# A change to a kernel

A Trainium2 kernel in raw Bass. Each change is traced through the code before it is run; then its result is given, and at the end why.

## The inputs

From the reference program:

~~~python
D_MODEL = 1024
BATCH = 1
SEQ = 2048
DEPTH = 2
DEC_BATCH = 8
DEC_SEQ = 4
PAST_LEN = 2048
PAGE_SIZE = 128
N_EVEN = (DEPTH + 1) // 2
N_ODD = DEPTH // 2
POOL_WINDOWS = (2, 4, 8, 16)
N_POOL_GROUPS = len(POOL_WINDOWS)
POOL_WIDTH = D_MODEL // 2
POOL_GROUP = POOL_WIDTH // N_POOL_GROUPS
POOL_BUF = max(POOL_WINDOWS) - 1
SB_HEADS = 8
SB_HEAD_DIM = (D_MODEL // 2) // SB_HEADS
SB_WIDTH = SB_HEADS * SB_HEAD_DIM
SB_BIAS_INIT = -8.0
Q_BLOCK = 128
EVEN_MIX = POOL_WIDTH + SB_WIDTH
EVEN_IN = POOL_WIDTH + 3 * SB_WIDTH + EVEN_MIX
DN_HEADS = 8
DN_KEY_DIM = 128
DN_VAL_DIM = 128
DN_QK = DN_HEADS * DN_KEY_DIM
DN_V = DN_HEADS * DN_VAL_DIM
DN_CONV_DIM = 2 * DN_QK + DN_V
CONV_WIDTH = 4
DN_CHUNK = 64
ODD_IN = DN_CONV_DIM + DN_V + 2 * DN_HEADS
NORM_EPS = 1e-6
kernel_name = 'pool_stickbreak_gdn_hybrid_step'
f32 = jnp.float32
~~~

The reference program's inputs, by name, type and shape:

~~~text
x_prompt: float32 [1, 2048, 1024]
x_sample: float32 [8, 4, 1024]
cache_pool: float32 [1, 8, 15, 512]
cache_k: float32 [1, 160, 128, 8, 64]
cache_v: float32 [1, 160, 128, 8, 64]
state_conv: float32 [1, 8, 3, 3072]
state_delta: float32 [1, 8, 8, 128, 128]
page_table: int32 [8, 16]
norm_even: float32 [1, 1024]
w_in_even: float32 [1, 1024, 3072]
w_pool: float32 [1, 4, 128, 128]
pool_scale: float32 [1, 512]
q_norm: float32 [1, 64]
k_norm: float32 [1, 64]
sb_bias: float32 [1, 8]
w_out_even: float32 [1, 1024, 1024]
norm_odd: float32 [1, 1024]
w_in_odd: float32 [1, 1024, 4112]
conv_w: float32 [1, 4, 3072]
a_log: float32 [1, 8]
dt_bias: float32 [1, 8]
o_norm: float32 [1, 128]
w_out_odd: float32 [1, 1024, 1024]
~~~

## The kernel

This version passes the check below. Parts that the changes do not touch are left out, as marked.

~~~python
import itertools
from contextlib import ExitStack
import numpy as np
import concourse.bass as bass
import concourse.mybir as mybir
F32 = mybir.dt.float32
F32R = mybir.dt.float32r
BF16 = mybir.dt.bfloat16
I32 = mybir.dt.int32
ALU = mybir.AluOpType
ACT = mybir.ActivationFunctionType
AX = mybir.AxisListType
P = 128
DM = 1024
KC = DM // P
SEQ = 2048
NT = SEQ // P
DB, DS = 8, 4
NS = DB * DS
PAST = 2048
# ... lines 21 to 23 left out
H0, HD = 8, 64
# ... lines 25 to 28 left out
H1, D1 = 8, 128
QK = H1 * D1
CONV = 3 * QK
CW = 4
# ... lines 33 to 59 left out
    at, parts = {}, []
# ... lines 61 to 63 left out
        at[name] = (n, n + a.shape[1])
# ... lines 65 to 68 left out
    for dst, src in pairs:
        eng.dma_start(dst, src, allow_slow_non_contiguous=True).then_inc(sem, 16)
# ... lines 71 to 74 left out
class Stage:
    def __init__(self, nc, tag):
        self.nc, self.tag, self.ctx = nc, tag, ExitStack()
        self.sems = []
# ... lines 79 to 85 left out
    def sb(self, name, shape, dt=F32):
        return self.ctx.enter_context(self.nc.sbuf_tensor(f"{self.tag}_{name}", shape, dt))
    def ps(self, name, shape=(P, 512)):
        return self.ctx.enter_context(self.nc.psum_tensor(f"{self.tag}_ps_{name}", list(shape), F32))
    def sem(self, name):
        self.sems.append(self.nc.alloc_semaphore(name=f"{self.tag}_{name}"))
        return self.sems[-1]
    def block(self):
        return self.ctx.enter_context(self.nc.Block())
class AheadB:
    def __init__(self, nc, io, cat):
        def at(name, shape, offset, dt=F32):
            return nc.alloc_sbuf_tensor_at(f"B_{name}", shape, dt, offset=offset)
        self.KB, self.CW = 4, 4 * P
        self.SMALL, self.V, self.QK = 179872, 181824, 206720
        self.QK_END = self.QK + 3 * 3 * self.CW * 4
        self.ident, self.mask_f = at("ident", [P, P], self.SMALL), at("mask_f", [P, P], self.SMALL + 512)
# ... lines 103 to 110 left out
        self.s_in, self.s_cast, self.s_v, self.s_gate = (nc.alloc_semaphore(name=f"B_{n}") for n in (
            "loaded", "cast", "v_in0", "last_gate_stored"))
        self.s_qk = [nc.alloc_semaphore(name=f"B_chunk_in{i}") for i in range(2)]
        self.sems = [self.s_in, self.s_cast, self.s_v, self.s_gate] + self.s_qk
    def load_qk(self, eng, io, dst, pr, c, hh, s):
        cols = slice(c * self.CW, (c + 1) * self.CW)
        rows = slice(64 * hh, 64 * hh + 64)
        eng.dma_start(dst[64:128, :, :].bitcast(F32), io["turned"][rows, pr, 0:3, cols]).then_inc(s, 16)
        eng.dma_start(dst[0:64, 0, :].bitcast(F32), io["turned"][rows, pr, 3, cols]).then_inc(s, 16)
        eng.dma_start(dst[0:64, 1:3, :].bitcast(F32), io["turned"][rows, pr, 1:3, cols]).then_inc(s, 16)
# ... lines 121 to 128 left out
def stage_a(nc, io, cat, ahead):
    with Stage(nc, "A") as st:
        sb, ps, sem = st.sb, st.ps, st.sem
        NTT = NT + 1
        TOK = SEQ + NS
        NB = 5
        BT = TOK // NB
        LP = SEQ - (NB - 1) * BT
        RING, SRING = 12, 3
# ... lines 138 to 141 left out
        STRIPS = [(kind, g) for g in range(NG) for kind in "ug"] + [("g", g) for g in range(NG, 2 * NG)]
        NST = len(STRIPS)
# ... lines 144 to 146 left out
        ident = sb("ident", [P, P])
# ... lines 148 to 150 left out
        half = sb("half", [P, H0])
# ... lines 152 to 157 left out
        with ExitStack() as early:
            def tmp(name, shape, dt=F32):
                return early.enter_context(nc.sbuf_tensor(f"A_{name}", shape, dt))
# ... lines 161 to 178 left out
        s_w = [sem(f"w_in{k}") for k in range(2)]
        s_w0 = [sem(f"w_first{k}") for k in range(KC)]
        s_whi, s_wlo, s_free = sem("w_hi"), sem("w_lo"), sem("w_chunk_used")
# ... lines 182 to 200 left out
        block = st.block()
# ... lines 202 to 204 left out
        def rows_of(t):
            return NS if t == NT else P
# ... lines 207 to 327 left out
        def _(pe):
# ... lines 329 to 374 left out
            def mix(g, n):
# ... lines 376 to 384 left out
            def strip(s):
                kind, g = STRIPS[s]
                if kind == "u":
                    turn_hist(g)
                pe.wait_ge(s_slo, s + 1)
                hi, lo = strip_w(s)
                for n in range(NB):
                    if s > 0:
                        pe.wait_ge(s_yev[n], s)
                    elif n == 0:
                        pe.wait_ge(s_xlo, 2 * NTT)
                    elif n >= 2:
                        pe.wait_ge(s_ev, ITEMS)
                    dst, cols = p_y[n][:, 0:BT], slice(n * BT, (n + 1) * BT)
                    for k in range(KC):
                        pe.matmul(dst, hi[:, k, :], xT_hi[:, k, cols], start=(k == 0), stop=False)
                        pe.matmul(dst, hi[:, k, :], xT_lo[:, k, cols], start=False, stop=False)
                        mm = pe.matmul(dst, lo[:, k, :], xT_hi[:, k, cols], start=False, stop=(k == KC - 1))
                    mm.then_inc(s_y[n], 1)
                    if 2 <= s <= 2 * NG and s % 2 == 0:
                        mix(s // 2 - 1, n)
                if kind == "g" and g < NG:
                    turn_rows(g)
# ... lines 408 to 421 left out
        def _(act):
# ... lines 423 to 443 left out
            def w_hi(n):
# ... lines 445 to 513 left out
        def _(dve):
# ... lines 515 to 521 left out
            def w_lo(n):
# ... lines 523 to 649 left out
        def _(pool):
            pool.memset(half[:, :], -0.5).then_inc(s_half, 1)
            pool.wait_ge(s_half, 1)
            def norm(t):
                m, slot = rows_of(t), slice(t % 2, t % 2 + 1)
                pool.wait_ge(s_ss, t + 1)
                pool.tensor_scalar(ms[0:m, slot], ss[0:m, slot], 1.0 / DM, EPS, ALU.mult, ALU.add).then_inc(s_ms, 1)
# ... lines 657 to 659 left out
                pool.tensor_tensor(rstd[0:m, slot], ms[0:m, slot], half[0:m, 0:1], ALU.pow).then_inc(s_rs, 1)
            def head_norm(i):
# ... lines 662 to 667 left out
                pool.tensor_tensor(hr[0:m, :], hms[0:m, :], half[0:m, :], ALU.pow).then_inc(s_hr, 1)
# ... lines 669 to 679 left out
class Ahead:
    def __init__(self, nc, io, cat, ctx):
        def sb(name, shape, dt=F32):
            return ctx.enter_context(nc.sbuf_tensor(f"C_{name}", shape, dt))
# ... lines 684 to 691 left out
        self.xn = sb("xn", [P, DM])
        self.pg_held = sb("pg_held", [P, self.HELD, W0])
        self.table = sb("table", [1, DB * NPG], I32)
        self.ident, self.row_head = sb("ident", [P, P]), sb("row_head", [P, P])
        self.mask_new, self.to_token = (sb(n, [P, self.GROUPS * NS]) for n in ("mask_new", "to_token"))
        self.own_head = sb("own_head", [P, W0])
        self.bias_h = sb("bias_h", [H0, 1])
        self.qT2, self.k_new2 = (sb(n, [P, 2, 4, NS]) for n in ("qT2", "k_new2"))
        self.v_new = sb("v_new", [NS, W0])
        self.loads = [(self.qT2[:, 0, :, :], io["turned"][:, :, 3, NT * P:NT * P + NS]),
# ... lines 702 to 706 left out
                      (self.ident[:, :], const("ident")), (self.row_head[:, :], const("row_head")),
                      (self.mask_new[:, :], const("mask_new")), (self.own_head[:, :], const("own_head")),
# ... lines 709 to 715 stand in the diff
            eng.dma_start(self.pg_held[:, n, :], io["cache_k"][0, bass.ds(phys, 1), :, :, :].rearrange(
                "o p h d -> p (o h d)")).then_inc(self.s_page[n], 16)
    def w_raw(self, k):
        if k < 4:
            return self.aT[:, :, :, :].rearrange("p g j i -> p (g j i)")[:, k * DM:(k + 1) * DM]
        if k < 6:
            return self.left[:, (k - 4) * DM:(k - 3) * DM]
        return self.own[:, :, :].rearrange("p g n -> p (g n)") if k == 6 else self.xn[:, :]
def stage_b(nc, io, cat, early, ahead):
    with Stage(nc, "B") as st:
        sb, ps, sem = st.sb, st.ps, st.sem
        KB = 4
        CW_ = KB * P
        PAIRS, CHUNKS, CRING = H0 // 2, NT // KB, 6
        Z, A, LT, LA = 4, 4, 3, 4
        ident, ident_b, mask, bias, one, warm = early.ident, early.ident_b, early.mask, early.bias, early.one, early.warm
        def skip(to):
            sb(f"up_to_{to}", [P, (to - nc.sbuf_base) // 4])
# ... lines 734 to 738 left out
        skip(early.V + KB * W0 * 4)
        take = sb("take", [P, A, CW_])
        a = sb("a", [P, A, CW_])
        skip(early.QK_END)
# ... lines 743 to 746 left out
        s_set, s_cast = sem("set"), early.s_cast
        st.sems += early.sems
        s_qk = early.s_qk + [sem(f"chunk_in{i}") for i in range(2, CRING)]
# ... lines 750 to 756 stand in the diff
            n = 2 * slot + hh
            return early.qk[n] if n < 3 else qk_ring[:, n - 3, :, :]
        def v_of(t):
            return early.v[:, t, :] if t < KB else v_rest[:, t - KB, :]
        units = [(pr, t, j, hh) for pr in range(PAIRS) for t in range(NT) for j in range(t // KB + 1) for hh in range(2)]
# ... lines 762 to 787 left out
        def load_qk(eng, pr, c, hh):
            slot = (pr * CHUNKS + c) % CRING
            early.load_qk(eng, io, qk(slot, hh), pr, c, hh, s_qk[slot])
        @block.sync
        def _(sp):
            def chunk(pr, c):
                g = pr * CHUNKS + c
                if g >= CRING:
                    old = g - CRING
                    last = first_of[old // CHUNKS + 1, 0] if old // CHUNKS + 1 < PAIRS else N
                    sp.wait_ge(s_z, last)
                for hh in range(2):
                    load_qk(sp, pr, c, hh)
# ... lines 801 to 807 stand in the diff
                    half = pr * CHUNKS + c
                    if half < 2:
                        chunk(1, half)
                    if half == 2:
                        sp.dma_start(ahead.table[:, :], io["page_table"].rearrange("b n -> (b n)").unsqueeze(0)).then_inc(
                            ahead.s_table, 16)
                        load_all(sp, ahead.s_in, ahead.loads)
                    if half == 3:
                        for k in range(KC):
                            sp.dma_start(ahead.w_raw(k), io["w_out_even"][0, k * P:(k + 1) * P, :]).then_inc(ahead.s_w, 16)
# ... lines 818 to 823 stand in the diff
                        chunk(pr + 1, 2)
                        chunk(pr + 1, 3)
# ... lines 826 to 833 stand in the diff
            pe.wait_ge(early.s_in, 16 * len(early.loads))
            pe.wait_ge(s_cast, 3)
            def score(n):
                pr, t, j, hh = units[n]
                if j == 0 and hh == 0 and t % KB == 0:
                    g = pr * CHUNKS + t // KB
# ... lines 840 to 844 left out
                q = qk((pr * CHUNKS + t // KB) % CRING, hh)[:, 0, t % KB * P:(t % KB + 1) * P]
# ... lines 846 to 857 left out
            def turn(n):
                pr, t, j, hh = units[n]
                lo, hi = keys(t, j)
                pe.wait_ge(s_a, n + 1)
# ... lines 862 to 866 left out
            def times_v(m):
                pr, t, j, _ = units[2 * m]
                lo, hi = keys(t, j)
                half = pr * CHUNKS + t // KB
# ... lines 871 to 874 left out
                if half >= 2 and j == 0 and t % KB == 0:
                    pe.wait_ge(s_o, half - 1)
                cols = slice(t % KB * P, (t % KB + 1) * P)
                for q in range(hi - lo):
                    for hh in range(2):
                        h = 2 * pr + hh
                        mm = pe.matmul(p_o[half % 2][hh * HD:(hh + 1) * HD, cols], v_of(lo + q)[:, h * HD:(h + 1) * HD],
# ... lines 882 to 884 left out
            for m in range(N // 2 + LA):
# ... lines 886 to 890 left out
                        turn(2 * (m - LT) + hh)
                if m >= LA:
# ... lines 893 to 899 stand in the diff
                pr, t, j, hh = units[n]
# ... lines 901 to 903 left out
                if n >= A:
                    act.wait_ge(s_a, n - A + 1)
# ... lines 906 to 925 left out
        def _(dve):
            dve.wait_ge(s_set, 3)
            def scan(n):
# ... lines 929 to 936 left out
                if over is not None:
                    dve.wait_ge(s_a, over + 1)
# ... lines 939 to 949 left out
            def out(m):
                pr, t, j, hh = units[2 * m]
                if j == t // KB and t % KB == KB - 1:
                    dve.wait_ge(s_av, m + 1)
                    half = pr * CHUNKS + t // KB
                    if half >= 2:
                        dve.wait_ge(s_oo[half % 2], 16 * (half // 2))
                    dve.tensor_copy(o_sb[:, half % 2, :], p_o[half % 2][:, :]).then_inc(s_o, 1)
# ... lines 958 to 967 left out
        def _(pool):
# ... lines 969 to 971 left out
            for n, (pr, t, j, hh) in enumerate(units):
# ... lines 973 to 975 left out
                if pr == 2 and t == j == hh == 0:
                    pool.wait_ge(ahead.s_table, 16)
# ... lines 978 to 980 left out
                if n == 0:
                    pool.wait_ge(early.s_gate, 16 * NG)
                if n >= A:
                    pool.wait_ge(s_at, n - A + 1)
                pool.tensor_tensor(a[:, n % A, 0:w], take[:, n % A, 0:w], buf[:, hh, at + 1:at + 1 + w],
                                   ALU.mult).then_inc(s_a, 1)
class AheadD:
    def __init__(self, nc, io, cat):
        def at(name, shape, offset, dt=F32):
# ... lines 990 to 996 stand in the diff
        self.w_hi = at("w_hi", [P, 2, KC, P], self.W + 2 * slot, F32R)
# ... lines 998 to 1005 stand in the diff
                                          for n in ("w_in", "xT_in", "h1_stored"))
        self.sems = [self.s_in, self.s_xhi, self.s_xlo, self.s_wg, self.s_whi, self.s_wlo, self.s_xo]
        self.sems += self.s_w + self.s_xt + self.s_ho
    def load_w(self, eng, io, c, slot):
        eng.dma_start(self.w_raw[:, slot, :, :], io["w_in_odd"].rearrange("o (k p) n -> p (o k) n", p=P)[
            :, :, bass.ds(c * P, P)]).then_inc(self.s_w[slot], 16)
# ... lines 1012 to 1016 left out
    def split_lo(self, dve, n):
        dve.wait_ge(self.s_xhi, n + 1)
        dve.tensor_tensor(self.x_lo[n][:, :, :], self.x_lo[n][:, :, :].bitcast(F32), self.x_hi[n][:, :, :].bitcast(F32),
                          ALU.subtract).then_inc(self.s_xlo, 1)
def stage_c(nc, io, cat, ahead, late):
    with Stage(nc, "C") as st:
        sb, ps, sem = st.sb, st.ps, st.sem
# ... lines 1024 to 1033 stand in the diff
        xT = sb("xT", [P, KC, P])
        aT, left, own, xn, table, ident, mask_new, own_head, to_token, row_head = (
# ... lines 1036 to 1045 left out
        p_t, p_y, p_k = ([ps(f"{n}{i}") for i in range(2)] for n in ("t", "y", "k"))
        p_z, p_o = ps("z"), ps("o")
# ... lines 1048 to 1055 stand in the diff
        s_h, s_ss, s_ms, s_rs = (sem(n) for n in ("h1_ready", "squares", "mean_square", "rstd"))
        s_ho, s_xo = late.s_ho, late.s_xo
        s_xn, s_ht, s_xr = (sem(n) for n in ("normed", "h1_turned", "xT_ready"))
        s_page = ahead.s_page + [sem(f"page_in{i}") for i in range(HELD, RING)]
# ... lines 1060 to 1062 left out
        s_keep, s_take, s_scan, s_a = (sem(n) for n in ("keep", "take", "scanned", "weighed"))
        s_av, s_own, s_tok, s_out = (sem(n) for n in ("page_summed", "own_kept", "by_token", "o_written"))
        block = st.block()
        KG = GROUPS * NPG
        CHUNKS = [(PAST, NK)] + [(c * W0, (c + 1) * W0) for c in range(PAST // W0 - 1, -1, -1)]
        NCH = len(CHUNKS)
# ... lines 1069 to 1109 left out
        def load_page(eng, n):
# ... lines 1111 to 1118 left out
            eng.dma_start(pg(n), io[f"cache_{kind}"][0, bass.ds(phys, 1), :, :, :].rearrange("o p h d -> p (o h d)")).then_inc(
                s_page[n % RING], 16)
# ... lines 1121 to 1128 left out
        def tile(t):
            return {NT - 1: NT, NT: NT - 1}.get(t, t)
        def rows_of(t):
            return NS if tile(t) == NT else P
        SAMPLE = NT - 1
# ... lines 1134 to 1143 stand in the diff
                else:
                    sp.dma_start(h1[:, t % 2, :], io["x_prompt"][0, tile(t) * P:(tile(t) + 1) * P, :]).then_inc(s_x[t % 2], 16)
            def store_xT(t):
                m, at = rows_of(t), tile(t) * P
                sp.wait_ge(s_xr, t * 2 + 2)
                sp.dma_start(io["xT"][:, :, at:at + m], xT[:, :, 0:m]).then_inc(s_xo, 16)
            def store_h1(t):
                m = rows_of(t)
                sp.wait_ge(s_h, t * 2 + 2)
                sp.dma_start(io["h1"][tile(t), 0:m, :], h1[0:m, t % 2, :]).then_inc(s_ho[t % 2], 16)
            def next_x(t):
# ... lines 1155 to 1161 stand in the diff
            load_x(1)
            next_group(sp, 0, 0)
            p = 1
            for j in range(NT - 1):
                for i in range(4):
# ... lines 1167 to 1169 left out
                    if i == 0:
                        sp.wait_ge(s_mlo, 2 * j + 2)
                        sp.wait_ge(s_mhi, 2 * j + 1)
                        load_mix(j + 2)
# ... lines 1174 to 1180 left out
            sp.dma_start(late.g_odd[:, :], io["norm_odd"].rearrange("o (k p) -> p (o k)", p=P),
                         allow_slow_non_contiguous=True).then_inc(late.s_in, 16)
            sp.dma_start(late.ident[:, :], io["consts"][:, cat["ident"][0]:cat["ident"][1]]).then_inc(late.s_in, 16)
            late.load_w(sp, io, 0, 0)
            for n in range(late.FIRST):
                sp.wait_ge(s_xo, 16 * -(-(n + 1) * late.BT // P))
# ... lines 1187 to 1435 left out
        def _(dve):
# ... lines 1437 to 1472 left out
            def sample_work(p):
# ... lines 1474 to 1482 left out
                if chain(p) is not None:
# ... lines 1484 to 1492 left out
                    dve.tensor_tensor(xs[:, g, lo:hi], xs[:, g, lo:hi], left[:, lo + 1:hi + 1], ALU.mult).then_inc(s_a, 1)
# ... lines 1494 to 1508 left out
            def split_w(ks):
                for k in ks:
                    dve.wait_ge(s_whi, k + 1)
                    dve.tensor_tensor(w_lo[:, k, :], ahead.w_raw(k), w_hi[:, k, :].bitcast(F32), ALU.subtract).then_inc(s_wlo, 1)
# ... lines 1513 to 1518 left out
            for j in range(NT - 1):
                for i in range(4):
# ... lines 1521 to 1531 left out
                    if i == 2 and j == NT - 2:
                        dve.wait_ge(s_tok, 1)
                        dve.tensor_copy(o_new[:, :, :], p_z[:, 0:H0 // 2 * NS].rearrange("p (q n) -> p q n", n=NS)).then_inc(
                            s_out, 1)
                        dve.wait_ge(s_out, 1)
                        gate_o(SAMPLE)
                    if i == 3:
                        m_lo(j + 1)
            residual(SAMPLE - 1, 1)
            gate_o(NT)
            m_lo(NT)
            for n in range(2):
                residual(SAMPLE, n)
            dve.wait_ge(late.s_in, 32)
            dve.wait_ge(late.s_w[0], 16)
            dve.tensor_tensor(late.w_raw[:, 0, :, :], late.w_raw[:, 0, :, :],
                              late.g_odd[:, :].unsqueeze(2).to_broadcast([P, KC, P]), ALU.mult).then_inc(late.s_wg, 1)
            dve.wait_ge(late.s_wg, 1)
            dve.tensor_copy(late.w_hi[:, 0, :, :], late.w_raw[:, 0, :, :]).then_inc(late.s_whi, 1)
# ... lines 1551 to 1559 stand in the diff
            pool.memset(left[:, NK:NK + 1], 1.0).then_inc(s_set, 1)
            pool.memset(half[:, :], -0.5).then_inc(s_half, 1)
            pool.wait_ge(s_half, 1)
            load_group(pool, 1, 1)
            def norm(t):
                m = rows_of(t)
                pool.wait_ge(s_ss, t + 1)
                pool.tensor_scalar(ms[0:m, :], ss[0:m, :], 1.0 / DM, EPS, ALU.mult, ALU.add).then_inc(s_ms, 1)
                pool.wait_ge(s_ms, t + 1)
                at_least(pool, s_xn, t)
                pool.tensor_tensor(rstd[0:m, :], ms[0:m, :], half[0:m, :], ALU.pow).then_inc(s_rs, 1)
# ... lines 1571 to 1579 left out
            for t in range(SAMPLE - 1, NT + 1):
                norm(t)
def stage_d(nc, io, cat, gd, late, ahead):
    with Stage(nc, "D") as st:
        sb, ps, sem = st.sb, st.ps, st.sem
        NB, BT, TOK, FIRST = late.NB, late.BT, late.TOK, late.FIRST
        LP = SEQ - (NB - 1) * BT
        NCV = CONV // P
        NST = NCV + H1
# ... lines 1589 to 1603 stand in the diff
            x_lo.append(sb(f"x_lo{n}", [P, KC, BT], F32R))
        ba = sb("ba", [2 * H1, TOK])
        p_y = [ps(f"y{i}") for i in range(NB)]
        p_r = ps("r")
        s_in, s_set, s_pre, s_prc = sem("loaded"), sem("set"), sem("small_turned"), sem("small_out")
        s_xt = late.s_xt + [sem(f"xT_in{i}") for i in range(FIRST, NB)]
        s_w, s_xhi, s_xlo, s_wg, s_whi, s_wlo = late.s_w, late.s_xhi, late.s_xlo, late.s_wg, late.s_whi, late.s_wlo
        st.sems += late.sems
# ... lines 1612 to 1614 left out
        s_o = [sem("stored"), ahead.s_strip]
        s_rs, s_last = sem("rows_stored"), sem("last_rows")
        block = st.block()
        STEPS = 2 * CW
        BA = NCV + 2
        ZS = [c if c < BA else c + 1 for c in range(NST)]
# ... lines 1621 to 1623 left out
        s_v, s_a, s_p = sem("vector_step"), sem("scalar_step"), sem("sums")
        s_rt, s_rc, s_gs = sem("grow_turned"), sem("grow_copied"), sem("grow_stored")
        at = itertools.accumulate([0] + [P] * 4 + [DB, H1, H1, 2 * T * H1] + [T * H1] * 5 + [DB * H1, P])
        room = [ext[:, 0, a:b] for a, b in itertools.pairwise(at)]
        tri, tri_samp, last_samp, ones, own, rate, dt, bt, y_, e_, sp_, g_, gap, gb, grow = room
# ... lines 1629 to 1640 left out
        def _(sp):
            conv = early_rows(ba, ahead)
            state = io["state_conv"].rearrange("o b r c -> (o b r) c")
            for n in range(FIRST, NB):
                sp.wait_ge(late.s_xo, 16 * min(NT + 1, -(-(n + 1) * BT // P)))
                if n == NB - 1:
                    for i in range(2):
                        sp.wait_ge(late.s_ho[i], 16 * (NT // 2 + 1 - i))
                late.load_x(sp, io, x_lo[n][:, :, :], n, s_xt[n])
            sp.dma_start(conv[0], io["conv_w"][0, :, 0:SEQ]).then_inc(s_in, 16)
            sp.dma_start(conv[1], io["conv_w"][0, :, SEQ:CONV]).then_inc(s_in, 16)
            sp.dma_start(out[0:HB, 0, 0:SEQ], state[:, 0:SEQ]).then_inc(s_in, 16)
            sp.dma_start(out[0:HB, 1, 0:CONV - SEQ], state[:, SEQ:CONV]).then_inc(s_in, 16)
# ... lines 1654 to 1660 left out
            def body(c, slot, nth, more=True):
# ... lines 1662 to 1669 left out
                sp.dma_start(io["strips"][bass.ds(c, 1), :, :].rearrange("o p n -> p (o n)"),
# ... lines 1671 to 1676 left out
            def load_late(q):
                sp.wait_ge(s_wlo, q - 1)
                if q == BA:
                    sp.dma_start(w_raw[:, q % 2, :, 0:2 * H1], io["w_in_odd"].rearrange("o (k p) n -> p (o k) n", p=P)[
                        :, :, ODD_IN - 2 * H1:ODD_IN]).then_inc(s_w[q % 2], 16)
                else:
# ... lines 1683 to 1688 stand in the diff
                    load_late(q + 2)
                body(c, c % 2, c // 2, more=False)
# ... lines 1691 to 1694 left out
                if c == NST - 2:
                    sp.wait_ge(s_rc, 1)
                    sp.dma_start(io["grow"], grow).then_inc(s_gs, 16)
            sp.wait_ge(s_gs, 16)
            sp.wait_ge(s_o[0], 16 * NST // 2)
            sp.wait_ge(s_rs, 32 * NCV)
        @block.tensor
        def _(pe):
            def turn_small():
                conv = early_rows(ba, ahead)
                pe.wait_ge(s_in, 16 * 4)
                pe.wait_ge(late.s_in, 32)
                for c in range(NCV):
                    half, at = divmod(c * P, SEQ)
                    mm = pe.transpose(p_r[:, c * CW:(c + 1) * CW], conv[half][:, at:at + P], ident[0:CW, 0:CW])
                mm.then_inc(s_pre, 1)
                for c in range(NCV):
                    half, at = divmod(c * P, SEQ)
# ... lines 1713 to 1859 left out
        def _(dve):
# ... lines 1861 to 1927 left out
            def softplus():
# ... lines 1929 to 1938 left out
                dve.wait_ge(s_a, 5)
# ... lines 1940 to 1945 left out
                dve.tensor_tensor(gb.rearrange("p (b h) -> p b h", h=H1), g3[:, NT, :].unsqueeze(1).to_broadcast([P, DB, H1]),
                                  own.unsqueeze(2).to_broadcast([P, DB, H1]), ALU.mult).then_inc(s_v, 1)
# ... lines 1948 to 1953 left out
            def grow_out():
                dve.wait_ge(s_rt, 1)
                dve.tensor_copy(grow, p_r[:, 2 * H1 * T:2 * H1 * T + P]).then_inc(s_rc, 1)
# ... lines 1957 to 1971 left out
def stage_e(nc, io, cat, gd, early, ahead):
    with Stage(nc, "E") as st:
        sb, ps, sem = st.sb, st.ps, st.sem
        U = 4
# ... lines 1976 to 1978 left out
        NB = P // BK
        SW = 4
        LA, LB, LV = 8, 1, 1
        KR, TR, LR = 10, 9, 8
        NL = 3
        HF = P // 2
# ... lines 1985 to 1999 stand in the diff
        ln = sb("ln", [P, LR, U, P])
# ... lines 2001 to 2005 left out
        uf = sb("uf", [P, 2, U, P])
# ... lines 2007 to 2014 stand in the diff
        ssk, ssq, sso = (sb(n, [P, NW, U]) for n in ("ssk", "ssq", "sso"))
        rk, nbr, nb2, brk, kf, rq, rq2, fo = (sb(n, [P, NW, U]) for n in ("rk", "nbr", "nb2", "brk", "kf", "rq", "rq2", "fo"))
# ... lines 2017 to 2026 stand in the diff
        s_ck, s_cq, s_oc, s_co = sem("k_columns"), sem("q_columns"), sem("o_columns"), sem("o_factor")
# ... lines 2028 to 2038 left out
        s_oo, s_fin = ahead.s_oo, ahead.s_fin
        st.sems += early.sems
        block = st.block()
# ... lines 2042 to 2044 left out
        def flat(a):
            return a.rearrange("p u i -> p (u i)")
# ... lines 2047 to 2050 left out
        def real(w):
            return 0 <= w < NW
# ... lines 2053 to 2059 stand in the diff
        def blocks_out(eng, s, which):
            at = SW * s % LR
# ... lines 2062 to 2071 left out
        @block.sync
        def _(sp):
# ... lines 2074 to 2092 stand in the diff
                if w >= 2:
                    sp.wait_ge(s_kq, w - 1)
                    sp.wait_ge(s_qe, w - 1)
                sp.dma_start(q[:, w % 2, :, :], strip(0, w)).then_inc(s_qv[w % 2], 16)
                sp.dma_start(v[:, w % 2, :, :], strip(2, w)).then_inc(s_qv[w % 2], 16)
# ... lines 2098 to 2104 stand in the diff
                sp.dma_start(z[:, w % 2, :, :], strip(3, w)).then_inc(s_z[w % 2], 16)
            def gather(s):
# ... lines 2107 to 2123 left out
            def store(w):
                sp.wait_ge(s_oT, w + 1)
                c, h = w // GR, w % GR * U
                sp.dma_start(io["oT"][h:h + U, :, c * P:(c + 1) * P].rearrange("h p n -> p h n"), oT[:, w % 2, :, :]).then_inc(
# ... lines 2128 to 2131 left out
            for w in slots:
# ... lines 2133 to 2150 left out
                if w == NW // 2:
                    for i in range(2):
                        sp.wait_ge(s_oo[i], 16)
# ... lines 2154 to 2159 left out
        def _(pe):
            pe.wait_ge(early.s_in, n_early)
            def turn_k(w):
                if w > 0:
                    pe.wait_ge(s_kin[w % KR], 16 * (w // KR + (w % KR > 0)))
# ... lines 2165 to 2559 left out
        def _(pool):
# ... lines 2561 to 2590 left out
            def columns_q(w):
# ... lines 2592 to 2594 left out
                pool.tensor_tensor(rq[:, w, :], ssq[:, w, :], half[:, :], ALU.pow).then_inc(s_cq, 1)
# ... lines 2596 to 2599 left out
            def columns_o(w):
# ... lines 2601 to 2606 left out
                pool.tensor_tensor(fo[:, w, :], sso[:, w, :], half[:, :], ALU.pow).then_inc(s_oc, 1)
                pool.wait_ge(s_oc, 3 * w + 3)
                pool.tensor_tensor(fo[:, w, :], fo[:, w, :], rq[:, w, :], ALU.mult).then_inc(s_co, 1)
            def mask_level(w):
# ... lines 2611 to 2616 left out
                pool.tensor_tensor(nm[:, w % 2, :, :], ln[:, w % LR, :, :],
                                   level4[:, :].unsqueeze(1).to_broadcast([P, U, P]), ALU.mult).then_inc(s_nm, 1)
# ... lines 2619 to 2636 left out
class AheadE:
    def __init__(self, nc, io, cat, ctx):
        def sb(name, shape):
            return ctx.enter_context(nc.sbuf_tensor(f"E_{name}", shape, F32))
        self.ident, self.both = sb("ident", [P, P]), sb("k_and_mask", [P, H1, P])
        self.k_first, self.mask_l = self.both[:, 0:4, :], self.both[:, 4:8, :]
        self.loads = [(self.k_first[:, :, :], io["strips"][H1:H1 + 4, :, 0:P].rearrange("h p n -> p h n")),
# ... lines 2644 to 2650 stand in the diff
            return ctx.enter_context(nc.sbuf_tensor(f"F_{name}", shape, F32))
        def const(name, rows=P, cols=None):
            return io["consts"][0:rows, cat[name][0]:cat[name][1] if cols is None else cat[name][0] + cols]
        self.ident, self.own, self.own_cols = ident, sb("own", [P, DB]), sb("own_cols", [P, DB, NS])
        self.mask, self.strict = sb("mask", [NS, NS]), sb("strict", [NS, NS])
        self.g_o, self.src = sb("g_o", [P, 1]), sb("src", [P, 4, H1, NS])
        self.w_first, self.w_more = sb("w_first", [P, DM]), sb("w_more", [P, 4, DM])
        self.o_first = sb("o_first", [P, H1, P])
        self.loads = [(self.src[:, n, :, :], io["strips"][n * H1:(n + 1) * H1, :, SEQ:SEQ + NS].rearrange("h p t -> p h t"))
                      for n in range(4)]
        self.loads += [(self.own[:, :], const("own_batch")),
# ... lines 2662 to 2666 left out
                       (self.o_first[:, :, :], io["oT"][:, :, 0:P].rearrange("h p n -> p h n"))]
        self.s_in, self.s_fin = nc.alloc_semaphore(name="F_loaded"), nc.alloc_semaphore(name="E_state_stored")
        self.s_oo = [nc.alloc_semaphore(name=f"E_oT_stored{i}") for i in range(2)]
        self.sems = [self.s_in, self.s_fin] + self.s_oo
def stage_f(nc, io, cat, gd, early, ahead):
    with Stage(nc, "F") as st:
        sb, ps, sem = st.sb, st.ps, st.sem
        HALVES = 2 * (NT + 1)
        w_hi, w_lo = (sb(n, [P, H1, DM], F32R) for n in ("w_hi", "w_lo"))
# ... lines 2676 to 2678 left out
        ident, own, own_cols, mask, strict, g_o, src = (ahead.ident, ahead.own, ahead.own_cols, ahead.mask, ahead.strict,
                                                        ahead.g_o, ahead.src)
        half = sb("half", [NS, 2 * H1])
        k_tok, q_tok, kb, kt, kw, sq_k, qe = (sb(n, [NS, H1, D1]) for n in (
            "k_tok", "q_tok", "kb", "kt", "kw", "sq_k", "qe"))
        sq_q = qe
        vb = early.both[0:NS, :, :]
        vn = kb
# ... lines 2687 to 2692 left out
        att, m, n_, r, u = (sb(x, [NS, H1, NS]) for x in ("att", "m", "n", "r", "u"))
# ... lines 2694 to 2696 left out
        oT = sb("oT", [P, H1, NS])
        p_y = [ps(f"y{i}") for i in range(2)]
        p = [ps(f"b{i}") for i in range(6)]
        KW = 5
        s_w = {k: sem(f"w_in{k}") for k in range(KW, H1)}
        s_whi, s_wlo = sem("w_hi"), sem("w_lo")
        s_o_in = [sem(f"o_in{i}") for i in range(2)]
# ... lines 2704 to 2706 left out
        s_in, s_state, s_half = ahead.s_in, sem("state_in"), sem("half_set")
        st.sems += ahead.sems
        s_tr, s_sq, s_ss, s_sse, s_rn = (sem(n) for n in ("turned", "squares", "sums", "sums_eps", "norms"))
        s_vb, s_kn, s_qn, s_kb, s_kw, s_kt, s_qe = (sem(n) for n in ("vb", "k_normed", "q_normed", "kb", "kw", "kt", "q_exp"))
# ... lines 2711 to 2720 left out
        block = st.block()
# ... lines 2722 to 2726 left out
        GROW = 12
        LAST = GROW + H1 + 1
        def rows_of(t):
            return NS if t == NT else P
# ... lines 2731 to 2780 left out
        def _(pe):
# ... lines 2782 to 2866 left out
            def grow(h):
                pe.wait_ge(s_kt, 1)
                pe.wait_ge(s_vx, h + 1)
                for n in range(2):
                    if h > 0:
                        pe.wait_ge(s_new, 2 * (h - 1) + n + 1)
                    pe.matmul(p[4 + n][:, :], kt[:, h, :], vx[:, h % 2, 4 * n:4 * n + 4, :].rearrange("p b d -> p (b d)"),
                              start=True, stop=True).then_inc(s_ds, 1)
# ... lines 2875 to 2957 left out
        def _(dve):
# ... lines 2959 to 3025 left out
            def grow(h):
                dve.wait_ge(s_fade, h + 1)
                for n in range(2):
                    dve.wait_ge(s_ds, 2 * h + n + 1)
                    dve.tensor_tensor(state[:, 4 * n:4 * n + 4, h, :], state[:, 4 * n:4 * n + 4, h, :],
                                      p[4 + n][:, :].rearrange("p (b d) -> p b d", d=D1), ALU.add).then_inc(s_new, 1)
# ... lines 3032 to 3108 left out
def build(nc, io, cat):
    first = AheadB(nc, io, cat)
    stage_a(nc, io, cat, first)
    with ExitStack() as ctx:
        ahead = Ahead(nc, io, cat, ctx)
        stage_b(nc, io, cat, first, ahead)
        late = AheadD(nc, io, cat)
        stage_c(nc, io, cat, ahead, late)
    with nc.sbuf_tensor("gd", [P, 6, NT + 1, H1], F32) as gd, ExitStack() as ctx:
        early = AheadE(nc, io, cat, ctx)
        stage_d(nc, io, cat, gd, late, early)
        ahead = AheadF(nc, io, cat, ctx, early.ident)
# ... lines 3121 to 3129 left out
    io = {}
    for name, a in arrays.items():
        io[name] = nc.dram_tensor(f"in_{name}", a.shape, mybir.dt.from_np(a.dtype), kind="ExternalInput").ap()
    for name, shape in OUTS:
        io[name] = nc.dram_tensor(f"out_{name}", shape, F32, kind="ExternalOutput").ap()
    for name, shape in SCRATCH:
        io[name] = nc.dram_tensor(f"scratch_{name}", shape, F32, kind="Internal").ap()
# ... lines 3137 to 3139 left out
~~~

## The check

Each version is built for the chip and then run in the instruction-level simulator with its race detector on. The run must end, and the outputs must be finite and agree with the reference within bounds. A version can fail by a data race, a semaphore race, a deadlock, NaN or inf, wrong values, a read of memory that it has not written, or a refusal by the build. The simulator fills memory that was never written with NaN and refuses most reads of bytes that still belong to an earlier tile. The race detector takes semaphore waits and drains, with what follows from them, as order. Queue order serves between TensorE's matmuls and transposes, except in the row-tile case below; on another engine it does not order a compute instruction's write after an earlier compute instruction's read, whatever the distance. It also counts as data races, when nothing orders them, two engines on one PSUM bank and 32-partition quadrant, reads included; two matmuls from different row tiles of one tiling mode into one bank and quadrant; and two Pool instructions in which different Q7 cores both read or both write the same 16 partitions, the cores being counted from each operand's start partition. A wait on an engine's compute instruction covers its earlier compute instructions. Most reads of SBUF or PSUM bytes last written under another tensor's name are refused, padding included.

## Change 1, to the kernel above

~~~diff
--- before.py
+++ after.py
@@ -709,7 +709,17 @@
                       (self.to_token[:, :], const("to_token"))]
         self.s_in, self.s_table, self.s_w = (nc.alloc_semaphore(name=f"C_{n}") for n in ("loaded", "table_in", "w_in"))
         self.s_page = [nc.alloc_semaphore(name=f"C_page_held{i}") for i in range(self.HELD)]
-        self.sems = [self.s_in, self.s_table, self.s_w] + self.s_page
+        self.s_oo, self.s_mix_in, self.s_o_in = ([nc.alloc_semaphore(name=f"{n}{i}") for i in range(2)]
+                                                 for n in ("B_o_stored", "C_mix_in", "C_o_in"))
+        self.sems = [self.s_in, self.s_table, self.s_w] + self.s_page + self.s_oo + self.s_mix_in + self.s_o_in
+        self.MIX = nc.sbuf_base + KC * DM * 4
+        self.MIX_END = self.MIX + (2 * KC + 8) * P * 4
+        self.mix = nc.alloc_sbuf_tensor_at("C_mix", [P, 2, KC, P], F32, offset=self.MIX)
+        self.o_in = nc.alloc_sbuf_tensor_at("C_o_in", [P, 2, 4, P], F32, offset=self.MIX + 2 * KC * P * 4)
+    def load_mix(self, eng, io, t, at, m, sample):
+        eng.dma_start(self.mix[:, t % 2, :, 0:m], io["mixT"][:, :, at:at + m]).then_inc(self.s_mix_in[t % 2], 16)
+        if not sample:
+            eng.dma_start(self.o_in[:, t % 2, :, :], io["oT_even"][:, :, at:at + P]).then_inc(self.s_o_in[t % 2], 16)
     def load_pages(self, eng, io, odd):
         for n in range(odd, self.HELD, 2):
             phys = eng.value_load(self.table[0:1, n * NPG:n * NPG + 1], min_val=0, max_val=io["cache_k"].shape[1] - 1)
@@ -750,7 +760,7 @@
         s_v = [early.s_v] + [sem(f"v_in{i}") for i in range(1, CHUNKS)]
         s_z, s_take, s_keep, s_scan, s_a = (sem(n) for n in ("scored", "take", "keep", "scanned", "weighed"))
         s_at, s_aT, s_av, s_o = sem("a_turned"), [sem("aT_by_act"), sem("aT_by_dve")], sem("pair_times_v"), sem("o_ready")
-        s_oo = [sem(f"o_stored{i}") for i in range(2)]
+        s_oo = ahead.s_oo
         block = st.block()
         END = NT * P
         def qk(slot, hh):
@@ -801,7 +811,7 @@
             for c in range(1, CHUNKS):
                 if c > 1:
                     load_qk(sp, 0, c, 0)
-                    load_qk(sp, 0, c, 1)
+                load_qk(sp, 0, c, 1)
                 early.load_v(sp, io, v_rest[:, (c - 1) * KB:c * KB, :], c, s_v[c])
             for pr in range(PAIRS):
                 for c in range(CHUNKS):
@@ -818,6 +828,9 @@
                     if half == 4:
                         sp.wait_ge(ahead.s_table, 16)
                         ahead.load_pages(sp, io, 0)
+                    if half == PAIRS * CHUNKS - 2:
+                        sp.wait_ge(s_oo[0], 16 * (half // 2))
+                        ahead.load_mix(sp, io, 0, 0, P, False)
                     sp.wait_ge(s_o, half + 1)
                     sp.dma_start(io["oT_even"][:, pr, c * CW_:(c + 1) * CW_], o_sb[:, half % 2, :]).then_inc(s_oo[half % 2], 16)
                     if c == CHUNKS - 1 and pr + 1 < PAIRS:
@@ -826,8 +839,6 @@
                         if pr + 2 < PAIRS:
                             chunk(pr + 2, 0)
                             chunk(pr + 2, 1)
-            for i in range(2):
-                sp.wait_ge(s_oo[i], 16 * (PAIRS * CHUNKS // 2))
             sp.wait_ge(early.s_gate, 16 * NG)
         @block.tensor
         def _(pe):
@@ -893,7 +904,6 @@
                     times_v(m - LA)
         @block.scalar
         def _(act):
-            load_qk(act, 0, 1, 1)
             act.wait_ge(s_cast, 3)
             act.activation(warm[:, :], bias[:, 0, 0:1], ACT.Sigmoid)
             def weights(n):
@@ -990,7 +1000,7 @@
             return nc.alloc_sbuf_tensor_at(f"D_{name}", shape, dt, offset=offset)
         self.NB, self.TOK = 5, SEQ + NS
         self.BT, self.FIRST = self.TOK // self.NB, 2
-        self.W, self.X = 24384, 174720
+        self.W, self.TABLES, self.X = 24384, 53344, 175648
         slot, block = KC * P * 4, KC * self.BT * 4
         self.W_END = self.W + 6 * slot
         self.w_raw = at("w_raw", [P, 2, KC, P], self.W)
@@ -998,8 +1008,8 @@
         self.w_lo = [at(f"w_lo{i}", [P, KC, P], self.W + (4 + i) * slot, F32R) for i in range(2)]
         self.x_hi, self.x_lo = ([at(f"x_{n}{i}", [P, KC, self.BT], self.X + (2 * i + m) * block, F32R)
                                  for i in range(self.FIRST)] for m, n in enumerate(("hi", "lo")))
-        self.ident = at("ident", [P, P], self.X + 4 * block)
-        self.g_odd = at("g_odd", [P, KC], self.X + 4 * block + P * 4)
+        self.ident = at("ident", [P, P], self.TABLES)
+        self.g_odd = at("g_odd", [P, KC], self.TABLES + P * 4)
         self.s_in, self.s_xhi, self.s_xlo, self.s_wg, self.s_whi, self.s_wlo, self.s_xo = (
             nc.alloc_semaphore(name=f"D_{n}") for n in ("gain_in", "xT_hi", "xT_lo", "w_scaled", "w_hi", "w_lo", "xT_stored"))
         self.s_w, self.s_xt, self.s_ho = ([nc.alloc_semaphore(name=f"D_{n}{i}") for i in range(2)]
@@ -1024,10 +1034,11 @@
         GB, GROUPS, NK, HELD = ahead.GB, ahead.GROUPS, ahead.NK, ahead.HELD
         RING = 8
         n_phys = io["cache_k"].shape[1]
-        w_hi, w_lo = (sb(n, [P, KC, DM], F32R) for n in ("w_hi", "w_lo"))
+        w_hi = sb("w_hi", [P, KC, DM], F32R)
+        sb("mix_and_o_in", [P, (ahead.MIX_END - nc.sbuf_base) // 4])
+        w_lo = sb("w_lo", [P, KC, DM], F32R)
         half = sb("half", [P, 1])
-        mix = sb("mix", [P, 2, KC, P])
-        o_in = sb("o_in", [P, 2, 4, P])
+        mix, o_in = ahead.mix, ahead.o_in
         mT_hi, mT_lo = (sb(n, [P, 2, KC, P], F32R) for n in ("mT_hi", "mT_lo"))
         h1 = sb("h1", [P, 2, DM])
         ss, ms, rstd = (sb(n, [P, 1]) for n in ("ss", "ms", "rstd"))
@@ -1048,8 +1059,7 @@
         s_in, s_w, s_table = ahead.s_in, ahead.s_w, ahead.s_table
         st.sems += ahead.sems
         s_half, s_set = sem("half_set"), sem("set")
-        s_mix_in = [sem(f"mix_in{i}") for i in range(2)]
-        s_o_in = [sem(f"o_in{i}") for i in range(2)]
+        s_mix_in, s_o_in = ahead.s_mix_in, ahead.s_o_in
         s_x = [sem(f"x_in{i}") for i in range(2)]
         s_whi, s_wlo = sem("w_hi_ready"), sem("w_lo_ready")
         s_og, s_mhi, s_mlo, s_y = (sem(n) for n in ("o_gated", "mT_hi", "mT_lo", "projected"))
@@ -1134,10 +1144,10 @@
         @block.sync
         def _(sp):
             def load_mix(t):
-                m, at = rows_of(t), tile(t) * P
-                sp.dma_start(mix[:, t % 2, :, 0:m], io["mixT"][:, :, at:at + m]).then_inc(s_mix_in[t % 2], 16)
-                if t != SAMPLE:
-                    sp.dma_start(o_in[:, t % 2, :, :], io["oT_even"][:, :, at:at + P]).then_inc(s_o_in[t % 2], 16)
+                if t == NT - 4:
+                    for i in range(2):
+                        sp.wait_ge(ahead.s_oo[i], 16 * (H0 // 2 * NT // 4 // 2))
+                ahead.load_mix(sp, io, t, tile(t) * P, rows_of(t), t == SAMPLE)
             def load_x(t):
                 if t == SAMPLE:
                     sp.dma_start(h1[0:NS, t % 2, :], io["x_sample"].rearrange("b t d -> (b t) d")).then_inc(s_x[t % 2], 16)
@@ -1155,7 +1165,6 @@
                 sp.wait_ge(s_ho[t % 2], 16 * (t // 2 + 1))
                 sp.wait_ge(s_xn, t + 1)
                 load_x(t + 2)
-            load_mix(0)
             load_group(sp, 1, 0)
             load_mix(1)
             load_x(0)
@@ -1551,9 +1560,10 @@
             dve.wait_ge(late.s_whi, 1)
             dve.tensor_tensor(late.w_lo[0][:, :, :], late.w_raw[:, 0, :, :], late.w_hi[:, 0, :, :].bitcast(F32),
                               ALU.subtract).then_inc(late.s_wlo, 1)
+            late.split_lo(dve, 0)
             for n in range(2):
-                late.split_lo(dve, n)
                 residual(NT, n)
+            late.split_lo(dve, 1)
         @block.gpsimd
         def _(pool):
             pool.memset(qz[:, :, :, :, :], 0.0).then_inc(s_set, 1)
@@ -1589,15 +1599,16 @@
         HB = DB * (CW - 1)
         w_raw, w_hi, w_lo, g_odd, ident = late.w_raw, late.w_hi, late.w_lo, late.g_odd, late.ident
         sb("early", [P, (late.W_END - nc.sbuf_base) // 4])
-        ext = sb("ext", [P, 2, CW - 1 + SEQ])
         ext_s = sb("ext_s", [P, 2, DB, CW - 1 + DS])
         last_s = sb("last_s", [P, 2, HB])
         taps = sb("taps", [P, NCV, CW])
         hist = sb("hist", [P, NCV, HB])
         tap = sb("tap", [P, 2, CW])
-        out = sb("out", [P, 2, TOK])
         rows_p = sb("rows_p", [CW - 1, P])
         rows_s = sb("rows_s", [HB, P])
+        sb("up_to_grow", [P, (ahead.GROW - nc.sbuf_base) // 4])
+        ext = sb("ext", [P, 2, CW - 1 + SEQ])
+        out = sb("out", [P, 2, TOK])
         x_hi, x_lo = late.x_hi[:], late.x_lo[:]
         for n in range(FIRST, NB):
             x_hi.append(sb(f"x_hi{n}", [P, KC, BT], F32R))
@@ -1683,6 +1694,10 @@
                     load_w(q - 1, q % 2)
             for c in range(NCV, NST):
                 q = ZS[c]
+                if c == NST - 1:
+                    sp.wait_ge(s_gs, 16)
+                    sp.wait_ge(s_a, 9)
+                    ahead.load_slots(sp, io)
                 if c == BA:
                     load_late(q + 1)
                 if q + 2 <= NST:
@@ -1985,15 +2000,18 @@
         QT = P // 4
         ident, mask_l = early.ident, early.mask_l
         n_early = 16 * len(early.loads)
+        sb("early_slots", [P, (early.K_END - nc.sbuf_base) // 4])
         mask_a = sb("mask_a", [P, U, P])
         level4 = sb("level4", [P, P])
         g_o = sb("g_o", [P, 1])
         half = sb("half", [P, U])
         nbeta, ngc = (sb(n, [P, NT, H1]) for n in ("nbeta", "ngc"))
-        k_ring = sb("k", [P, KR - 1, U, P])
         q, v = (sb(n, [P, 2, U, P]) for n in ("q", "v"))
         z = sb("z", [P, 2, U, P])
-        grow_l, grow_a = sb("grow_l", [P, 4, U, P]), sb("grow_a", [P, 2, U, P])
+        on = sb("on", [P, U, P])
+        vb = sb("vb", [P, 2, U, P])
+        k_ring = sb("k", [P, KR - 4, U, P])
+        grow_l, grow_a = early.grow_l, sb("grow_a", [P, 2, U, P])
         e_l = sb("e_l", [P, 2, U, P])
         e_a, dec_l, dec_a, erow = (sb(n, [P, U, P]) for n in ("e_a", "dec_l", "dec_a", "erow"))
         kt = sb("kt", [P, TR, U, P])
@@ -2007,8 +2025,8 @@
         gm = sb("gm", [P, U, HF])
         a5 = sb("a5", [P, U, QT])
         a6 = sb("a6", [HF, U, HF])
-        vb, qe, att = (sb(n, [P, 2, U, P]) for n in ("vb", "qe", "att"))
-        rr, vn, on = (sb(n, [P, U, P]) for n in ("rr", "vn", "on"))
+        qe, att = (sb(n, [P, 2, U, P]) for n in ("qe", "att"))
+        rr, vn = (sb(n, [P, U, P]) for n in ("rr", "vn"))
         oT = sb("oT", [P, 2, U, P])
         state = sb("state", [P, 2, H1, P])
         junk_k, junk_q, junk_o = (sb(n, [P, U, P]) for n in ("junk_k", "junk_q", "junk_o"))
@@ -2017,10 +2035,10 @@
         p_l = [ps(f"l{i}") for i in range(2)]
         p_a, p_b, p_c, p_d, p_r, p_o = (ps(n) for n in ("a", "b", "c", "d", "r", "o"))
         s_in, s_half, s_neg, s_zero = sem("loaded"), sem("half_set"), sem("negated"), sem("zeroed")
-        s_kin = [sem(f"k_in{i}") for i in range(KR)]
+        s_kin = [sem("k_in0")] + early.s_kin + [sem(f"k_in{i}") for i in range(4, KR)]
         s_qv = [sem(f"qv_in{i}") for i in range(2)]
         s_z = [sem(f"z_in{i}") for i in range(2)]
-        s_gl = [sem(f"grow_l_in{i}") for i in range(4)]
+        s_gl = early.s_gl
         s_ga = [sem(f"grow_a_in{i}") for i in range(2)]
         s_el, s_dl, s_tk, s_sqk, s_kt, s_kk, s_ln = (sem(n) for n in (
             "exponent_l", "decay_l", "k_turned", "k_squares", "kt_ready", "kk_product", "l_ready"))
@@ -2053,7 +2071,8 @@
         def cols(f, w):
             return gd[:, f, w // GR, w % GR * U:(w % GR + 1) * U]
         def k(w, u=slice(0, U)):
-            return early.k_first[:, u, :] if w % KR == 0 else k_ring[:, w % KR - 1, u, :]
+            n = w % KR
+            return early.k_first[:, u, :] if n == 0 else early.k_more[:, n - 1, u, :] if n < 4 else k_ring[:, n - 4, u, :]
         loads = [(flat(mask_a[:, :, :]), const("mask_tri")),
                  (level4[:, :], const("level4")),
                  (g_o[:, :], io["o_norm"].rearrange("o e -> e o"))]
@@ -2074,19 +2093,16 @@
             def strip(n, w):
                 c, h = w // GR, w % GR * U
                 return io["strips"][n * H1 + h:n * H1 + h + U, :, c * P:(c + 1) * P].rearrange("h p n -> p h n")
-            def grow(dst, w, s):
-                sp.dma_start(flat(dst), io["grow"][w * U:(w + 1) * U, :].rearrange("h n -> (h n)").unsqueeze(0).to_broadcast(
-                    [P, U * P])).then_inc(s, 16)
             def load_a(w):
+                if w < 4:
+                    return
                 if w >= KR + GR:
                     sp.wait_ge(s_p, w - KR - GR + 1)
                 elif w >= KR:
                     sp.wait_ge(s_kq, w - KR + 1)
-                if w > 0:
-                    sp.dma_start(k(w), strip(1, w)).then_inc(s_kin[w % KR], 16)
-                if w >= 4:
-                    sp.wait_ge(s_el, w - 3)
-                grow(grow_l[:, w % 4, :, :], w, s_gl[w % 4])
+                early.load_k(sp, io, k(w), w, s_kin[w % KR])
+                sp.wait_ge(s_el, w - 3)
+                early.load_grow(sp, io, grow_l[:, w % 4, :, :], w, s_gl[w % 4])
             def load_b(w):
                 if w == 0:
                     sp.wait_ge(early.s_strip, 16 * (4 * H1 // 2))
@@ -2098,7 +2114,7 @@
                 if w >= 2:
                     sp.wait_ge(s_ea, w - 1)
                     sp.wait_ge(s_er, w - 1)
-                grow(grow_a[:, w % 2, :, :], w, s_ga[w % 2])
+                early.load_grow(sp, io, grow_a[:, w % 2, :, :], w, s_ga[w % 2])
             def load_z(w):
                 if w >= 2:
                     sp.wait_ge(s_oT, w - 1)
@@ -2644,7 +2660,23 @@
                       (self.ident[:, :], io["consts"][:, cat["ident"][0]:cat["ident"][1]]),
                       (self.mask_l[:, :, :].rearrange("p u i -> p (u i)"), io["consts"][:, cat["mask_l"][0]:cat["mask_l"][1]])]
         self.s_in, self.s_strip = nc.alloc_semaphore(name="E_early_loaded"), nc.alloc_semaphore(name="E_last_strips_stored")
-        self.sems = [self.s_in, self.s_strip]
+        self.s_kin = [nc.alloc_semaphore(name=f"E_k_in{i}") for i in range(1, 4)]
+        self.s_gl = [nc.alloc_semaphore(name=f"E_grow_l_in{i}") for i in range(4)]
+        self.sems = [self.s_in, self.s_strip] + self.s_kin + self.s_gl
+        self.GROW, self.K, self.K_END = 54400, 62624, 62624 + 3 * 4 * P * 4
+        self.grow_l = nc.alloc_sbuf_tensor_at("E_grow_l", [P, 4, 4, P], F32, offset=self.GROW)
+        self.k_more = nc.alloc_sbuf_tensor_at("E_k_more", [P, 3, 4, P], F32, offset=self.K)
+    def load_grow(self, eng, io, dst, w, s):
+        eng.dma_start(dst.rearrange("p u i -> p (u i)"), io["grow"][w * 4:(w + 1) * 4, :].rearrange(
+            "h n -> (h n)").unsqueeze(0).to_broadcast([P, 4 * P])).then_inc(s, 16)
+    def load_k(self, eng, io, dst, w, s):
+        c, h = w // 2, H1 + w % 2 * 4
+        eng.dma_start(dst, io["strips"][h:h + 4, :, c * P:(c + 1) * P].rearrange("h p n -> p h n")).then_inc(s, 16)
+    def load_slots(self, eng, io):
+        for w in range(4):
+            if w > 0:
+                self.load_k(eng, io, self.k_more[:, w - 1, :, :], w, self.s_kin[w - 1])
+            self.load_grow(eng, io, self.grow_l[:, w, :, :], w, self.s_gl[w])
 class AheadF:
     def __init__(self, nc, io, cat, ctx, ident):
         def sb(name, shape):
~~~

### Trace

1. Hunks in order.
 - `Ahead`: `s_oo`, `s_mix_in`, `s_o_in` join `sems`. `mix` and `o_in` sit at `MIX = nc.sbuf_base + KC * DM * 4`. A shared `load_mix` is added.
 - Stage B: `s_oo = ahead.s_oo`. `load_qk(…,0,1,1)` moves from act to sp. Tile 0 of mix is loaded at half 14. The final waits on `s_oo` are removed.
 - `AheadD`: `X` becomes 175648; `ident` and `g_odd` move to 53344.
 - Stage C: a filler between `w_hi` and `w_lo`; shared semaphores; `load_mix` waits on `s_oo` at `t == NT - 4`; `load_mix(0)` is dropped; `split_lo` is reordered against `residual(NT, n)`.
 - Stage D: `ext` and `out` move after a filler to `ahead.GROW`; `load_slots` is called at c = 31.
 - Stage E: `grow_l` and three k slots become early buffers; `on` and `vb` move; `load_a` skips w < 4.
 - `AheadE`: new buffers at 54400 and 62624, with their semaphores and loaders.

2. `C_mix` addresses. `Ahead` ends at `sbuf_base`. Stage C first allocates `w_hi`, 8*1024*4 = 32768 bytes, so it ends at `MIX`. The filler reaches `MIX_END`, which is (16+8)*512 = 12288 bytes later, the size of the old `mix` (8192) plus `o_in` (4096). `mT_hi` and later tensors keep their addresses. Readers use `ahead.mix`, the name the DMA writes. These close.

3. The load at half 14 (PAIRS*CHUNKS = 16). It waits `s_oo[0] >= 16*7`, so halves 0, 2, …, 12 have landed. Tile 0 needs columns 0..127 of every pair, from halves 0, 4, 8 and 12: all covered. `mixT` needs the gate stores. Pool waits `early.s_gate` at n = 0 before any `s_a`, and half 12 lies behind that through PE and DVE. This closes.

4. Does that load overwrite live stage B bytes? The allocations at 734 to 738 are left out. If the chunk ring comes first, offset 32768 lies in entry 5 and the first `o_in` slot in entry 6. Those are slot 4, whose last chunk is g = 10 of pair 2, finished before half 12 was stored. Nothing printed contradicts the placement.

5. The moved `load_qk(sp, 0, 1, 1)`. The loop at c = 1 issues only hh = 1; hh = 0 of that chunk is entry n = 2, an early buffer. For c = 2 and 3 both are issued as before. `s_qk[1]` gets the same increments, so its waits are met.

6. The removed waits in stage B are `s_oo[0] >= 128` and `s_oo[1] >= 128`. Which stores do these cover that no other printed wait covers? DVE's `out` waits `16 * (half // 2)` on `s_oo[half % 2]`. At half 14 this is `s_oo[0] >= 112` (through half 12). At half 15 it is `s_oo[1] >= 112` (through half 13). The new sp wait is also 112. Halves 14 and 15 therefore leave stage B with no printed completion wait.

7. Which columns do these halves hold? `c * CW_` with `CW_` = 512. Half 14 is pr = 3, c = 2: columns 1024..1535, tiles 8, 9, 10 and 11. Half 15 is c = 3: columns 1536..2047, tiles 12 to 15.

8. Where does stage C wait? Only at `t == NT - 4`, which is 12, for `16 * (H0 // 2 * NT // 4 // 2)` = 16*8 = 128 on both. That covers half 15 for tiles 12 to 15. `load_mix(j + 2)` at j = 6 gives t = 8, with `at` = 1024, reading `io["oT_even"][:, :, 1024:1152]`, pair 3 included. Its printed waits are `s_mlo` 14 and `s_mhi` 13, which concern the mix slots. The half 14 store has no completion wait before it. The same holds for t = 9, 10 and 11.

9. Can something else order the store and the load? Both are issued on sp, but the Trainium skill's DMA page states that two DMAs through one engine or queue are not ordered, and that a later read may see stale data; only the full completion semaphore serves. The end of stage B waits only `early.s_gate`, a different store. A barrier of engines does not show that this sp DMA has landed; the kernel's own `s_gate` carries stage A stores into B, which points to stage ends not waiting for such DMAs. The stage exit lines (79 to 85) are left out. On the printed lines, the write of half 14 and the read of tile 8 are unordered DRAM accesses.

10. Tiles 1 to 7 are sound: half 12 is behind the sp wait, and half 13 is behind DVE's wait at half 15. The fault is confined to tiles 8..11.

11. Stage D sizes. From `W_END` = 24384+24576 = 48960: 448+192+384+2304+32+512+512 = 4384, giving 53344 = `TABLES`. Tables end at 53888, below 54400. `ext` (16408, padded 16416) and `out` (16640) end at 87456; six x blocks (79872) and `ba` (8320) end at 175648 = `X`. The last x block ends at 175648+53248 = 228896, below 229376.

12. `load_slots` overwrites `ext` at c = 31. `grow_l` ends at 62592, inside `ext[:, 0]` (to 62604). k slots at 62624 lie in `ext[:, 1]`, last used for conv strip 23, long stored. `s_gs` covers the `grow` source and `s_a >= 9` the scalar steps; the total of `s_a` is left out. Strips 8..15 have landed, as their out slots were reused many times.

13. Stage E waits. `s_kin[1..3]` and `s_gl[0..3]` get their first 16 from `load_slots`; `load_a` supplies the rest, each semaphore once per turn. K index: n = 1, 2 and 3 go to `k_more[n - 1]`, n ≥ 4 to `k_ring[n - 4]` with KR-4 = 6 slots. Consistent.

14. `split_lo` in stage C: `s_xlo` still counts 0 then 1, and both residuals of tile NT now precede the second split. No printed line makes a residual depend on it. `ident` at 53344 falls among `Ahead`'s early buffers; the preceding sp lines 1174 to 1180 are left out.

15. Ranking. The only fault shown by printed lines is the store of half 14 against the loads of tiles 8..11, with the waiting placed four tiles too late for `s_oo[0]`. It exists on every schedule, because no semaphore orders the pair, even if the store usually lands in time. The forecast is a data race in DRAM on `oT_even`; the remaining doubt is the unseen stage exit.

Verdict before the run: it fails with a data race (chance of passing: 17 in 100).

### Result

The version passed the check. It also gave the right result on a Trainium2 chip.

## Why change 1 passed

A near version failed with a data race:

~~~text
RaceCondition: Single-core race (core 0)
WRITE(D_ba) without proper synchronization with prior op READ(D_x_hi0_14950) which is PE instruction #8391, but this WRITE is only synchronized with PE instructions through #8388. The current op is SDMA packets on HWDGE queue of SP (qSPDynamicHW) engines 0,1,2,3 (#562 on engine 0).
Prior Instruction I-23144 :  PE Matmult out=[dt.float32@D_ps_y0_set:[[512, 128], [1, 416]]] in=[dt.float32r@D_x_hi0_14950_set:[[3328, 128], [1, 416]], dt.float32r@D_w_lo0_14948_set:[[1024, 128], [1, 128]]] start_tensor_calc=False stop_tensor_calc=False tile_size=(128, 128) tile_position=(0, 0) 
[cut]
~~~

From that version to this one:

~~~diff
--- before.py
+++ after.py
@@ -1001,5 +1001,5 @@
         self.NB, self.TOK = 5, SEQ + NS
         self.BT, self.FIRST = self.TOK // self.NB, 2
-        self.W, self.X = 24384, 174720
+        self.W, self.TABLES, self.X = 24384, 53344, 175648
         slot, block = KC * P * 4, KC * self.BT * 4
         self.W_END = self.W + 6 * slot
@@ -1009,6 +1009,6 @@
         self.x_hi, self.x_lo = ([at(f"x_{n}{i}", [P, KC, self.BT], self.X + (2 * i + m) * block, F32R)
                                  for i in range(self.FIRST)] for m, n in enumerate(("hi", "lo")))
-        self.ident = at("ident", [P, P], self.X + 4 * block)
-        self.g_odd = at("g_odd", [P, KC], self.X + 4 * block + P * 4)
+        self.ident = at("ident", [P, P], self.TABLES)
+        self.g_odd = at("g_odd", [P, KC], self.TABLES + P * 4)
         self.s_in, self.s_xhi, self.s_xlo, self.s_wg, self.s_whi, self.s_wlo, self.s_xo = (
             nc.alloc_semaphore(name=f"D_{n}") for n in ("gain_in", "xT_hi", "xT_lo", "w_scaled", "w_hi", "w_lo", "xT_stored"))
@@ -2010,5 +2010,5 @@
         z = sb("z", [P, 2, U, P])
         on = sb("on", [P, U, P])
-        oT = sb("oT", [P, 2, U, P])
+        vb = sb("vb", [P, 2, U, P])
         k_ring = sb("k", [P, KR - 4, U, P])
         grow_l, grow_a = early.grow_l, sb("grow_a", [P, 2, U, P])
@@ -2026,6 +2026,7 @@
         a5 = sb("a5", [P, U, QT])
         a6 = sb("a6", [HF, U, HF])
-        vb, qe, att = (sb(n, [P, 2, U, P]) for n in ("vb", "qe", "att"))
+        qe, att = (sb(n, [P, 2, U, P]) for n in ("qe", "att"))
         rr, vn = (sb(n, [P, U, P]) for n in ("rr", "vn"))
+        oT = sb("oT", [P, 2, U, P])
         state = sb("state", [P, 2, H1, P])
         junk_k, junk_q, junk_o = (sb(n, [P, U, P]) for n in ("junk_k", "junk_q", "junk_o"))
~~~

The tightest new placement is stage D's. With `ext` and `out` moved up to `ahead.GROW` = 54400, the chain is 54400 + 16408 + 16640, padded to 87456, then six x blocks (79872) and `ba` (8320), ending at exactly 175648. `self.X` = 175648 puts `x_hi0` directly behind it.

The near version had X = 174720, so the last 928 bytes of `ba` lay on `D_x_hi0`. `conv = early_rows(ba, ahead)` lets an SP DMA write there while PE still multiplies with the first x block. The message names that pair: `WRITE(D_ba)` against `READ(D_x_hi0_14950)`, PE #8391, synchronized only through #8388. Engines 0 to 3 fit a four-row `conv_w` load. Raising X also forced the tables out: behind the x blocks they would end at 229440, past 229376, so they moved to 53344..53888, below GROW.

The `oT_even` store of half 14 is likely ordered by the Trainium skill's DMA page: a semaphore increment lands only after every earlier write from that SDMA engine, across its queues. The store and the later SP mix loads span 128 partitions, hence 16 engines. `sp.wait_ge(s_mhi, 2 * j + 1)` at j = 6 follows the use of such loads.

The trace in hindsight. Steps 8 and 9 went wrong, and with them the last sentence of step 10, which confines to tiles 8..11 a fault that the run does not show. Step 8 said the waits "concern the mix slots" and stopped. Step 9 took the rule that a DMA's read is not ordered after an earlier DMA's write on one queue and assumed that only the store's own semaphore could cover it.

The same skill page says the increment is a strongly ordered write, so a completed 16-engine load issued later on sp also proves the earlier 16-engine sp store landed. Its warning that completion is not FIFO per issuing engine concerns a later DMA on fewer engines, which is not this case. Following `s_mlo` and `s_mhi` back to mix loads issued on sp after half 14 would have pointed to this before the run, though the lines that raise these two semaphores are left out. Step 15's "exists on every schedule" is therefore false, and the passing version does not have that fault as far as its runs show.

Step 11's byte sum was correct and closed the real risk, but step 15 did not rank that placement as the riskiest place.

To carry over. When a change drops a wait on a DMA store, check whether a later awaited DMA of the same queue covers all the same SDMA engines before calling the store unordered. When buffers at fixed offsets move, add the chain below them up to the byte.
